# A change to a kernel

A Trainium2 kernel in raw Bass. Each change is traced through the code before it is run; then its result is given, and at the end why.

## The inputs

From the reference program:

~~~python
D_MODEL = 1024
BATCH = 1
SEQ = 256
DEPTH = 4
N_MIXERS = 3
N_CONV_LAYERS = (DEPTH + 2) // 3
N_POOL_LAYERS = (DEPTH + 1) // 3
N_ATTN_LAYERS = DEPTH // 3
CONV_WIDTH = 3
POOL_WINDOWS = (2, 4, 8, 16)
N_POOL_GROUPS = len(POOL_WINDOWS)
POOL_GROUP_CH = D_MODEL // N_POOL_GROUPS
HEAD_DIM = 128
N_HEADS = D_MODEL // (2 * HEAD_DIM)
Q_BLOCK = 128
NUM_BUCKETS = 32
MAX_DISTANCE = 128
D_FF = ((8 * D_MODEL // 3 + 255) // 256) * 256
EPS = 1e-6
DEPTH_2 = 2
D_MIX = D_MODEL
ATT_HEAD_DIM = 64
ATT_WIDTH = D_MIX // 2
ATT_HEADS = ATT_WIDTH // ATT_HEAD_DIM
DILATED_GROUPS = ((128, 1), (512, 4), (2048, 16))
ROPE_THETA = 500000.0
ROPE_DIM = ATT_HEAD_DIM // 4
MLSTM_WIDTH = D_MIX - ATT_WIDTH
MLSTM_HEADS = 4
MLSTM_HEAD_DIM = MLSTM_WIDTH // MLSTM_HEADS
MLSTM_CHUNK = 64
CONV_WIDTH_2 = 5
N_GATES = 4
IN_WIDTH = 3 * ATT_WIDTH + 4 * MLSTM_WIDTH + N_GATES * MLSTM_HEADS
D_FF_2 = ((8 * D_MODEL // 3 + 127) // 128) * 128
N_NORMS = 6
NORM_EPS = 1e-6
NEG_BIG = -1e30
def setup_inputs(seed=0):
    out = dict(first_inputs(seed))
    for name, value in second_inputs(seed + 1).items():
        if name != "x":
            out[name + "_2"] = value
    return out
def setup_inputs(seed=0):
    import zlib
    import numpy as np
    out = dict(_drawn_inputs(seed))
    spreads = {}
    factors = {'conv_b_2': 8.0}
    for name, (base, spread) in spreads.items():
        noise = np.random.default_rng([zlib.crc32(name.encode()), seed]).standard_normal(out[name].shape)
        drawn = base * np.exp(spread * noise) if base else spread * noise
        out[name] = __import__('jax').numpy.asarray(drawn.astype(out[name].dtype))
    for name, factor in factors.items():
        out[name] = (out[name] * factor).astype(out[name].dtype)
    return out
~~~

## The kernel

This version passes the check below. Parts that the changes do not touch are left out, as marked.

~~~python
from contextlib import ExitStack
import numpy as np
import concourse.bass as bass
from concourse import mybir
F32 = mybir.dt.float32
F32R = mybir.dt.float32r
ALU = mybir.AluOpType
ACT = mybir.ActivationFunctionType
AX = mybir.AxisListType
P = 128
S = 256
H = S // P
D = 1024
KC = D // P
FF = 2816
W = 256
# ... lines 17 to 75 left out
    at, cols, parts = {}, 0, []
    for name, a in t.items():
        a = np.asarray(a, np.float32).reshape(P, -1)
        at[name] = (cols, a.shape[1])
# ... lines 80 to 92 left out
def plan_stages():
    kinds = ["conv", "ffn", "pool", "ffn", "attn", "ffn", "conv", "ffn",
             "ffn", "mix", "ffn", "ffn", "mix", "ffn"]
    stages, u0 = [], 0
    for n, kind in enumerate(kinds):
        st = {"kind": kind, "n": n, "u0": u0, "half": n >= 8 and kind == "ffn"}
# ... lines 99 to 119 left out
    loads, slots, before, last = [], [], [], [None] * (HI_RING + 1)
    for st in stages:
# ... lines 122 to 133 left out
class Seen:
    def __init__(self):
        self.n = {}
    def next(self, sem, k=1):
        self.n[sem.name] = self.n.get(sem.name, 0) + k
        return self.n[sem.name]
    def skip(self, sem, k):
        self.n[sem.name] = self.n.get(sem.name, 0) + k
    def now(self, sem):
        return self.n.get(sem.name, 0)
def build(nc, a, tab_at, tables, out, only=None):
    stages, total_units = plan_stages()
    hi_slot, hi_before, loaded_at = plan_units(stages)
    if only:
        stages = stages[:only]
# ... lines 149 to 153 left out
    def chunks(ap):
        return ap.rearrange("(c p) n -> p c n", p=P)
# ... lines 156 to 166 left out
    with ctx:
        def sb(name, shape, dt=F32, scope=ctx):
            return scope.enter_context(nc.sbuf_tensor(name, shape, dt))
        def sem(name):
            return ctx.enter_context(nc.semaphore(name))
# ... lines 172 to 176 left out
        Y = sb("Y", [P, H, D])
# ... lines 178 to 211 left out
        with ExitStack() as g:
            pool_y = sb("pool_y", [P, H, D], scope=g)
            sb("below_windows", [P, D], scope=g)
            windows = sb("windows", [P, H, 4, S], scope=g)
            pool_scale = sb("pool_scale", [P, D], scope=g)
        with ExitStack() as g:
            qT = sb("qT", [P, KC, S], scope=g)
            kT = sb("kT", [P, KC, S], scope=g)
            v_tok = sb("v_tok", [P, H, D], scope=g)
# ... lines 221 to 223 left out
            subln = sb("subln", [P, W], scope=g)
# ... lines 225 to 234 left out
        with ExitStack() as g:
            mqk = sb("mqk", [P, 8, S], scope=g)
            v_ext = sb("v_ext", [P, H, 4, 130], scope=g)
            out_gate = sb("out_gate", [P, H, 512], scope=g)
            with ExitStack() as early:
# ... lines 240 to 247 stand in the diff
            rope_c = sb("rope_c", [P, 2, S], scope=g)
            rope_s = sb("rope_s", [P, 2, S], scope=g)
# ... lines 250 to 260 stand in the diff
            gates = sb("gates", [P, H, 2, 2, 4], scope=g)
            f_abs = sb("f_abs", [P, H, 2, 4], scope=g)
            f_exp = sb("f_exp", [P, H, 2, 4], scope=g)
            f_ln = sb("f_ln", [P, H, 2, 4], scope=g)
            logf = sb("logf", [P, H, 2, 4], scope=g)
            cum = sb("cum", [P, H, 2, 4], scope=g)
            src = sb("src", [P, H, 2, 4], scope=g)
            decay = sb("decay", [P, 2, 4, S + P], scope=g)
# ... lines 269 to 274 stand in the diff
            cell_sum = sb("cell_sum", [P, 8], scope=g)
            cell_mean = sb("cell_mean", [P, 8], scope=g)
            cell_rstd = sb("cell_rstd", [P, 8], scope=g)
            a_prob = [sb(f"a_prob{i}", [P, H, S], scope=g) for i in range(3)]
            run_src = a_prob[0][0:4, :, :]
# ... lines 280 to 291 stand in the diff
        def pair(b):
            return psum[:, b, :].rearrange("p (c n) -> p c n", c=2)
        def acc(h):
            return psum[:, 2 * h:2 * h + 2, :].rearrange("p b n -> p (b n)")
# ... lines 296 to 312 left out
        in_read = sem("in_read")
# ... lines 314 to 325 left out
        pool_step = sem("pool_step")
        start_done = sem("start_done")
        bias_copied = sem("bias_copied")
# ... lines 329 to 334 stand in the diff
        lg_done = sem("lg_done")
        mx_ready = sem("mx_ready")
        ex_ready = sem("ex_ready")
# ... lines 338 to 346 left out
        wg_ready = sem("wg_ready")
# ... lines 348 to 356 left out
        rope_done = sem("rope_done")
# ... lines 358 to 370 left out
        def _(sp):
            def load(u, source):
                if u >= LO_RING:
                    sp.wait_ge(unit_used, u - LO_RING + 1)
                dst = raw[u % LO_RING][:].rearrange("p (c n) -> p c n", c=source.shape[1])
                sp.dma_start(dst, source).then_inc(raw_loaded[u % LO_RING], 16)
# ... lines 377 to 452 left out
            for h in range(H):
                sp.wait_ge(x_ready, 2 * H * (len(stages) - 1) + 2 * (h + 1))
# ... lines 455 to 457 left out
        def _(pe):
# ... lines 459 to 474 left out
            def arriving_rows(u, dst, h, ks, first, last):
                hi, lo = [w.rearrange("p (k n) -> p k n", k=len(ks))
                          for w in (w_hi[hi_slot[u]][:], w_lo[u % LO_RING][:])]
                rows = slice(h * P, (h + 1) * P)
# ... lines 479 to 492 left out
            def token_half(u, b, h, within=None):
                hi, lo = unit_there(u, KC)
                rows = slice(h * P, (h + 1) * P)
# ... lines 496 to 508 left out
            def pair_part(u, b, h, within=None):
                hi, lo = unit_there(u + b, KC // 2)
                rows = slice(h * P, (h + 1) * P)
# ... lines 512 to 540 left out
            def out_half(u, x_hi, x_lo, h, first, last, between=None):
                hi, lo = unit_there(u, 2)
                rows = slice(h * P, (h + 1) * P)
# ... lines 544 to 585 left out
            def ffn(u):
                def part(i, b, h, rows_come=False, low_last=False):
                    v = block_units(u, i)[b]
                    dst = bank(4 + 2 * (i % 2) + h)
                    rows = slice(h * P, (h + 1) * P)
# ... lines 591 to 666 left out
            def pool(u):
# ... lines 668 to 692 left out
                for h in range(H):
                    rows = slice(h * P, (h + 1) * P)
# ... lines 695 to 707 left out
            def attn(u):
                b_in, b_at = seen.now(in_read), seen.now(at_ready)
                def logits(hd):
                    if hd:
                        pe.wait_ge(mx_ready, seen.next(mx_ready, 2))
                    pe.wait_ge(in_read, b_in + ATTN_UNITS.index(("k", hd)) + 1)
# ... lines 714 to 744 left out
                for n in range(3, 12):
                    pe.wait_ge(in_read, b_in + n - 1)
# ... lines 747 to 778 left out
            def mix(u):
                b_in, b_rope, b_at, b_head, b_num, b_mx = (seen.now(s) for s in (
                    in_read, rope_done, at_ready, head_ready, num_read, mx_ready))
                def gate_rows(h, part):
                    G = pair(7)[0:16, :, :]
                    rows = slice(h * P, (h + 1) * P)
                    for k in range(part * KC // 2, (part + 1) * KC // 2):
                        pe.matmul(G[:, :, rows], wg_hi[:, k, :], xT[:, k, :, rows], start=k == 0, stop=False,
                                  skip_group_check=True)
# ... lines 788 to 797 left out
                pe.wait_ge(wg_ready, seen.next(wg_ready))
# ... lines 799 to 825 left out
                def rotate(n):
                    pe.wait_ge(in_read, b_in + n + 3)
                    if n >= 2:
                        pe.wait_ge(rope_done, b_rope + n - 1)
                    pe.matmul(bank((3, 7)[n % 2]), rot[:], rope[n % 2].rearrange("p c n -> p (c n)"),
                              start=True, stop=True).then_inc(rope_rot, 1)
                def key_query(hd):
                    if hd % 2 == 0:
                        pe.wait_ge(conv_out, seen.next(conv_out, 2))
                    for s in range(2):
                        mm = pe.matmul(pair(6)[:, s, :], mqk[:, 4 + hd, s * P:(s + 1) * P],
                                       mqk[:, hd, :], start=True, stop=True)
                    mm.then_inc(kq_done, 1)
                def sums(n):
# ... lines 840 to 843 left out
                    if n == 4:
                        pe.wait_ge(in_read, b_in + 12)
                    full, part = (0, 1) if d == 0 else (1, 0)
                    for h in range(H):
                        dst = bank(3 if n < 7 else 7)[:, h * 130:h * 130 + 130]
                        two = h == (1 if d == 0 else 0)
                        mm = pe.matmul(dst, wmat[n % 2][:, h * P:(h + 1) * P], v_ext[:, full, hd, :],
                                       start=True, stop=not two)
                        if two:
                            mm = pe.matmul(dst, wmat[n % 2][:, S:S + P], v_ext[:, part, hd, :],
                                           start=False, stop=True)
                    mm.then_inc(num_done, 1)
# ... lines 856 to 867 stand in the diff
                    if hd:
                        pe.wait_ge(at_ready, b_at + hd)
                    if hd == 7:
                        pe.wait_ge(in_read, b_in + 13)
                    for k in range(2):
                        for h in range(H):
                            mm = pe.transpose(pair(1 if hd < 7 else 4)[:, k, h * P:(h + 1) * P],
                                              a_prob[hd % 3][:, h, k * P:(k + 1) * P], ident[:])
                    mm.then_inc(at_done, 1)
                def head_out(hd):
                    pe.wait_ge(at_ready, b_at + hd + 1)
                    if hd in (2, 4):
                        pe.wait_ge(head_ready, b_head + hd // 2)
                    if hd == 4:
# ... lines 882 to 891 stand in the diff
                        if h == 0:
                            pe.wait_ge(in_read, b_in + max(n - 1, 2))
                        return feature_half(u + n, 4 + n % 2, h)
                    if n % 2 == 0:
                        pe.wait_ge(in_read, b_in + (9 + h if n == 10 else 11 + h))
# ... lines 897 to 957 left out
            pe.transpose(bank(7)[:, P:P + 16], rows_b[:], ident[0:16, 0:16]).then_inc(start_done, 1)
            for st in stages:
                {"ffn": ffn, "conv": conv, "pool": pool, "attn": attn, "mix": mix}[st["kind"]](st["u0"])
                if st["n"] == 0:
                    pe.wait_ge(bias_loaded, seen.next(bias_loaded, 16 * 2))
                    pe.matmul(bank(7)[0:4, :], relb[:], hot[:], start=True, stop=True).then_inc(start_done, 1)
        @block.scalar
        def _(act):
# ... lines 966 to 968 left out
            def copy(dst, source, **kw):
                return act.activation(dst, source, ACT.Copy, **kw)
            def split(u):
# ... lines 972 to 974 left out
                copy(w_hi[hi_slot[u]][:], raw[u % LO_RING][:]).then_inc(hi_ready, 1)
# ... lines 976 to 981 left out
            def load_gain(dst, st, which, loaded):
                g = norm_gain(st, which).rearrange("(a n) -> a n", a=1)
                act.dma_start(dst[:], g.broadcast_to([P, D])).then_inc(loaded, 16)
# ... lines 985 to 990 left out
            def transposed(h):
                for b in range(2):
                    act.wait_ge(xnT_done, seen.next(xnT_done))
                    copy(xT_hi[:, 4 * b:4 * b + 4, h * P:(h + 1) * P],
                         bank(2 * h + b).rearrange("p (k n) -> p k n", k=4)).then_inc(xt_hi, 1)
            def ffn(st):
# ... lines 997 to 999 left out
                for i in range(FFN_STEPS):
# ... lines 1001 to 1016 left out
                    copy(h_hi[h_slot(i)][:], h_turned[:]).then_inc(hh_ready, 1)
                    advance(min(second + 7, end + 2))
                seen.skip(prod_ready, 2 * FFN_STEPS)
            def conv(st):
                u = st["u0"]
                seen.skip(pads_ready, 1)
                for i in range(D // W):
# ... lines 1024 to 1026 left out
                    copy(gate[:], psum[:, 4:6, 0:W] if i == 0 else pair(4)).then_inc(gate_ready, 1)
                    advance(u + CONV_WITHIN[i])
                    if i == 0:
                        act.wait_ge(prodT_done, seen.next(prodT_done))
                        copy(u_pad[:, :, 1:1 + S], pair(4)).then_inc(u_ready, 1)
                    act.wait_ge(full_ready, seen.next(full_ready))
                    copy(h_hi[i % H_BUFFERS][:], h_full[:]).then_inc(hh_ready, 1)
                seen.skip(prod_ready, 1)
            def pool(st):
                advance(st["u0"] + 3)
                for g in range(4):
                    act.wait_ge(xnT_done, seen.next(xnT_done))
                    copy(xT_hi[:, 2 * g:2 * g + 2, :], pair(4 + g)).then_inc(xt_hi, 1)
                if st is not stages[-1]:
                    load_gain(gain_pre, stages[st["n"] + 1], 0, gain_pre_loaded)
            def attn(st):
# ... lines 1043 to 1050 left out
                def turned(hd):
                    act.wait_ge(at_done, seen.next(at_done))
                    copy(aT[hd % 2][:], pair(0 if hd < 3 else 6)).then_inc(at_ready, 1)
# ... lines 1054 to 1061 left out
                def high_part(hd):
                    act.wait_ge(xnT_done, seen.next(xnT_done))
                    copy(xT_hi[:, 2 * hd:2 * hd + 2, :], pair(4 + hd % 2)).then_inc(xt_hi, 1)
# ... lines 1065 to 1067 left out
                for n in range(12):
# ... lines 1069 to 1081 left out
                    e.then_inc(in_read, 1)
# ... lines 1083 to 1102 left out
            def mix(st):
# ... lines 1104 to 1106 left out
                b_in, b_conv = seen.now(in_read), seen.now(conv_sum)
# ... lines 1108 to 1114 left out
                def decays(n):
# ... lines 1116 to 1119 left out
                    for cols, s in ((slice(0, S), full), (slice(S, S + P), part)):
# ... lines 1121 to 1129 left out
                def heads_result(j):
                    act.wait_ge(pv_done, seen.next(pv_done, 2))
                    copy(out_hi[:, j, :], psum[:, 2, 0:S]).then_inc(xt_hi, 1)
                def pair_result(n, h):
                    part, c = MIX_UNITS[n]
# ... lines 1135 to 1141 stand in the diff
                def turned(hd):
                    act.wait_ge(at_done, seen.next(at_done))
                    copy(a_probT[hd % 2][:], pair(1 if hd < 7 else 4)).then_inc(at_ready, 1)
                advance(u + 3)
                for n in range(14):
# ... lines 1147 to 1153 left out
                    b = pair(4 + n % 2)
# ... lines 1155 to 1159 left out
                    elif part in ("aq", "ak"):
                        if n >= 4:
                            act.wait_ge(rope_done, seen.next(rope_done))
                        e = copy(rope[(n - 2) % 2], b)
# ... lines 1164 to 1170 left out
                    if 2 <= n < 10:
                        e.then_inc(in_read, 1)
                    if n == 1:
                        act.wait_ge(g_done, seen.next(g_done))
                        copy(gate_parts, pair(7)[0:16, :, :]).then_inc(gate_copied, 1)
                    if n in MIX_CONV_UNITS:
                        act.wait_ge(in_read, b_in + n + 1)
# ... lines 1178 to 1203 left out
                act.wait_ge(in_read, seen.next(in_read, 14))
# ... lines 1205 to 1207 left out
                copy(out_hi[:, 3, :], psum[:, 5, 0:S]).then_inc(xt_hi, 1)
                advance(u + 18)
                for b in range(2):
                    act.wait_ge(xnT_done, seen.next(xnT_done))
                    copy(xT_hi[:, 4 + 2 * b:6 + 2 * b, :], pair(6 + b)).then_inc(xt_hi, 1)
# ... lines 1213 to 1275 left out
        def _(dve):
            seen = Seen()
            cursor = [0]
            def link(ins):
                ins.then_inc(dve_step, 1)
                dve.wait_ge(dve_step, seen.next(dve_step))
            def f32(ap):
                return ap.bitcast(F32)
            def split(u):
                dve.wait_ge(hi_ready, u + 1)
                dve.tensor_tensor(w_lo[u % LO_RING][:], raw[u % LO_RING][:], f32(w_hi[hi_slot[u]][:]),
                                  ALU.subtract).then_inc(lo_ready, 1)
# ... lines 1288 to 1293 left out
            def scaled_rows(h):
                if h == 0:
                    dve.wait_ge(gain_pre_loaded, seen.next(gain_pre_loaded, 16))
                for b in range(2):
                    c = slice(b * 512, (b + 1) * 512)
                    dve.tensor_tensor(Y[:, h, c], X[:, h, c], gain_pre[:, c], ALU.mult).then_inc(xn_ready, 1)
# ... lines 1300 to 1307 left out
            def transposed(h):
                for b in range(2):
                    dve.wait_ge(xt_hi, seen.next(xt_hi))
                    cols = slice(h * P, (h + 1) * P)
                    dve.tensor_tensor(xT_lo[:, 4 * b:4 * b + 4, cols],
                                      bank(2 * h + b).rearrange("p (k n) -> p k n", k=4),
                                      f32(xT_hi[:, 4 * b:4 * b + 4, cols]), ALU.subtract).then_inc(xt_ready, 1)
            def low_of_h(i, source):
                dve.wait_ge(hh_ready, seen.next(hh_ready))
                i = h_slot(i)
                dve.tensor_tensor(h_lo[i][:], source, f32(h_hi[i][:]), ALU.subtract).then_inc(h_ready, 1)
            def turn_product(products):
                dve.wait_ge(prod_ready, products)
                rows = prod.rearrange("p h (c n) -> p h c n", c=2)
                cols = h_turned[:].rearrange("p c (h n) -> p h c n", h=H)
                for i in range(4):
                    for j in range(4):
                        ins = dve.transpose(cols[32 * j:32 * j + 32, :, :, 32 * i:32 * i + 32],
                                            rows[32 * i:32 * i + 32, :, :, 32 * j:32 * j + 32])
                ins.then_inc(hT_ready, 1)
# ... lines 1328 to 1347 left out
            def depthwise(dst, other, source, taps, width, k0, t0=0):
                for t in range(t0, width):
                    to = dst if (width - 1 - t) % 2 == 0 else other
                    frm = other if to is dst else dst
                    for c in range(2):
                        tap = taps(t, k0 + c)
                        x = source[:, c, t:t + S]
                        if t == 0:
                            ins = dve.tensor_scalar(to[:, c, :], x, tap, None, ALU.mult)
                        else:
                            ins = dve.scalar_tensor_tensor(out=to[:, c, :], in0=x, scalar=tap, in1=frm[:, c, :],
# ... lines 1359 to 1362 left out
            def conv(st):
# ... lines 1364 to 1368 left out
                for i in range(D // W):
# ... lines 1370 to 1373 left out
                    if i == 0:
                        dve.tensor_tensor(prod[:], gate[:], psum[:, 4:6, W:2 * W], ALU.mult).then_inc(prod_ready, 1)
                        advance(u + CONV_WITHIN[i])
                    else:
                        dve.tensor_tensor(u_pad[:, :, 1:1 + S], gate[:], pair(5), ALU.mult).then_inc(u_ready, 1)
# ... lines 1379 to 1382 left out
                    dve.tensor_tensor(h_full[:], conv_a[:], pair(6 + i % 2), ALU.mult).then_inc(full_ready, 1)
                    low_of_h(i, h_full[:])
            def pool(st):
                advance(st["u0"] + 3)
                dve.wait_ge(mixer_loaded, seen.next(mixer_loaded, 16 * 2))
                for g in range(4):
                    dve.wait_ge(xt_hi, seen.next(xt_hi))
                    c = slice(2 * g, 2 * g + 2)
                    dve.tensor_tensor(xT_lo[:, c, :], pair(4 + g), f32(xT_hi[:, c, :]),
                                      ALU.subtract).then_inc(xt_ready, 1)
            def attn(st):
# ... lines 1394 to 1397 left out
                dve.tensor_tensor_reduce(lam_prod2[:], lam_in[:, 2, :], lam_in[:, 3, :], 1.0, 0.0,
                                         ALU.mult, ALU.add, lam[:, 1:2]).then_inc(lam_dot, 1)
# ... lines 1400 to 1403 left out
                def logits(p):
# ... lines 1405 to 1408 left out
                    for h in range(H):
                        ins = dve.tensor_tensor_reduce(b[:, h, :], pair(6 + p % 2)[:, h, :], bias[:, p // 2, h, :],
                                                       -1.0, 3e38, ALU.add, ALU.min, neg_max[:, p % 4, h:h + 1])
                    ins.then_inc(mx_ready, 1)
                def weights(hd):
# ... lines 1414 to 1417 left out
                    for h in range(H):
                        ins = dve.tensor_scalar(probs[e][:, h, :], probs[e][:, h, :], coef[:, hd % 2, 1, h:h + 1],
                                                None, ALU.mult)
                    link(ins)
                    for h in range(H):
                        ins = dve.scalar_tensor_tensor(out=probs[p][:, h, :], in0=probs[p][:, h, :],
                                                       scalar=coef[:, hd % 2, 0, h:h + 1], in1=probs[e][:, h, :],
                                                       op0=ALU.mult, op1=ALU.add)
                    ins.then_inc(a_ready, 1)
                def output(hd):
                    dve.wait_ge(ors_ready, seen.next(ors_ready))
                    for h in range(H):
                        ins = dve.scalar_tensor_tensor(out=Y[:, h, hd * W:(hd + 1) * W],
# ... lines 1431 to 1433 left out
                    ins.then_inc(o_ready, 1)
                def low_part(hd):
                    dve.wait_ge(xt_hi, seen.next(xt_hi))
                    c = slice(2 * hd, 2 * hd + 2)
                    dve.tensor_tensor(xT_lo[:, c, :], pair(4 + hd % 2), f32(xT_hi[:, c, :]),
                                      ALU.subtract).then_inc(xt_ready, 1)
# ... lines 1440 to 1458 left out
                output(3)
                advance(u + 17)
                low_part(3)
# ... lines 1462 to 1469 stand in the diff
                b_in, b_rope, b_g, b_step = (seen.now(s) for s in (in_read, rope_done, g_act, g_step))
                scale_k = float(P) ** -0.5
                def taps(t, k):
                    return small[:, c0 + t * KC + k:c0 + t * KC + k + 1]
                def logs():
                    dve.wait_ge(g_done, seen.next(g_done, 2))
                    for h in range(H):
                        ins = dve.tensor_tensor(gates[:, h].rearrange("p d k n -> p (d k n)"),
                                                bank(0)[:, 16 * h:16 * h + 16], gbias[:], ALU.add)
                    link(ins)
# ... lines 1480 to 1483 left out
                    dve.tensor_scalar(f_exp[:], f_exp[:], 1.0, None, ALU.add).then_inc(g_in, 1)
                    link(dve.tensor_scalar(f_abs[:], f_pre, 0.0, None, ALU.min))
                    dve.wait_ge(g_act, seen.next(g_act))
                    dve.tensor_tensor(logf[:], f_abs[:], f_ln[:], ALU.subtract).then_inc(g_step, 1)
                def sources():
                    dve.wait_ge(g_done, seen.next(g_done))
                    link(dve.tensor_copy(cum[:], bank(6)[:, 0:16].rearrange("p (h d n) -> p h d n", h=H, d=2)))
                    dve.tensor_tensor(src[:], gates[:, :, :, 0, :], cum[:], ALU.subtract).then_inc(g_step, 1)
                def running_maxima():
                    dve.wait_ge(g_done, seen.next(g_done))
                    link(dve.tensor_copy(run_src.rearrange("p d n -> p (d n)"), bank(2)[0:4, :]))
# ... lines 1495 to 1499 left out
                def stabilisers():
                    dve.wait_ge(g_done, seen.next(g_done))
                    dve.tensor_tensor(m_col[:], cum[:], bank(6)[:, 16:32].rearrange("p (h d n) -> p h d n", h=H, d=2),
                                      ALU.add).then_inc(g_in, 1)
                def mask_exponents(d):
# ... lines 1505 to 1508 left out
                    dve.tensor_tensor(decay[:, d, :, S:S + P], other, mask, ALU.add)
                    dve.tensor_tensor(own, own, mask, ALU.add).then_inc(late_added, 1)
# ... lines 1511 to 1517 left out
                def rotary_position(n):
                    dve.wait_ge(rope_rot, seen.next(rope_rot))
                    if n:
                        dve.wait_ge(rope_done, b_rope + n)
                    first = 0 if n % 2 == 0 else 2
                    k = 2 * (n // 2) + 4 * (n % 2)
                    for c in range(2):
                        dve.tensor_tensor(rope_s[:, c, :], bank((3, 7)[n % 2])[:, c * S:(c + 1) * S],
                                          rotary[:, first + 1, :], ALU.mult)
# ... lines 1527 to 1533 stand in the diff
                    if d == 0:
                        dve.wait_ge(kq_done, seen.next(kq_done))
                    b = pair(6)
                    full, part = (0, 1) if d == 0 else (1, 0)
                    other = slice(P, S) if d == 0 else slice(0, P)
                    dve.scalar_tensor_tensor(out=wmat[n % 2][:, 0:S], in0=b[:, full, :], scalar=scale_k,
                                             in1=decay[:, d, hd, 0:S], op0=ALU.mult, op1=ALU.mult)
                    dve.scalar_tensor_tensor(out=wmat[n % 2][:, S:S + P], in0=b[:, part, other], scalar=scale_k,
                                             in1=decay[:, d, hd, S:S + P], op0=ALU.mult,
                                             op1=ALU.mult).then_inc(w_ready, 1)
                def head_cell(n):
# ... lines 1545 to 1548 left out
                    O = bank(3 if n < 7 else 7)[:, 0:260].rearrange("p (h n) -> p h n", h=H)
                    link(dve.tensor_tensor(den_max[:, d, :].unsqueeze(2), O[:, :, P:P + 1],
                                           floor[:, :, d, hd:hd + 1], ALU.max))
                    link(dve.scalar_tensor_tensor(out=den[:, d, :].unsqueeze(2), in0=O[:, :, P:P + 1], scalar=-1.0,
                                                  in1=den_max[:, d, :].unsqueeze(2), op0=ALU.mult, op1=ALU.max))
                    link(dve.reciprocal(den_inv[:, d, :], den[:, d, :]))
                    for h in range(H):
                        dst = cell[:, h, hd * P:(hd + 1) * P]
                        if d == 0:
                            ins = dve.tensor_scalar(dst, O[:, h, 0:P], den_inv[:, d, h:h + 1], None, ALU.mult)
                        else:
                            ins = dve.scalar_tensor_tensor(out=dst, in0=O[:, h, 0:P], scalar=den_inv[:, d, h:h + 1],
                                                           in1=dst, op0=ALU.mult, op1=ALU.add)
                    ins.then_inc(num_read, 1)
                    dve.wait_ge(num_read, seen.next(num_read))
                def attn_logits(hd):
                    dve.wait_ge(lg_done, seen.next(lg_done))
                    if hd >= 3:
                        dve.wait_ge(at_done, seen.next(at_done))
                    if hd == 1:
                        dve.wait_ge(run_stored, seen.next(run_stored, 16))
                    b = a_prob[hd % 3]
                    for h in range(H):
                        ins = dve.tensor_tensor_reduce(b[:, h, :], pair(0)[:, h, :], none[:, h, :], -1.0, 3e38,
                                                       ALU.add, ALU.min, a_max[:, hd % 3, h:h + 1])
                    ins.then_inc(mx_ready, 1)
                def attn_weights(hd):
                    dve.wait_ge(ex_ready, seen.next(ex_ready))
                    b = a_prob[hd % 3]
                    for h in range(H):
                        ins = dve.tensor_tensor_reduce(b[:, h, :], b[:, h, :], count[:, h, :], 1.0, 0.0,
                                                       ALU.mult, ALU.add, a_sum[:, hd % 3, h:h + 1])
                    link(ins)
                    link(dve.reciprocal(a_inv[:, hd % 3, :], a_sum[:, hd % 3, :]))
                    for h in range(H):
                        ins = dve.tensor_scalar(b[:, h, :], b[:, h, :], a_inv[:, hd % 3, h:h + 1], None, ALU.mult)
                    ins.then_inc(a_ready, 1)
                def low_part(c, source):
                    dve.wait_ge(xt_hi, seen.next(xt_hi))
                    dve.tensor_tensor(xT_lo[:, c, :], source, f32(xT_hi[:, c, :]), ALU.subtract).then_inc(xt_ready, 1)
                def low_of_heads(j):
                    dve.wait_ge(xt_hi, seen.next(xt_hi))
                    dve.tensor_tensor(out_lo[:, j, :], psum[:, 2 if j < 3 else 5, 0:S], f32(out_hi[:, j, :]),
                                      ALU.subtract).then_inc(head_ready, 1)
                seen.skip(pads_ready, 1)
                advance(u + 3)
                for n in range(14):
# ... lines 1596 to 1600 left out
                        sources()
                    if n == 3:
                        running_maxima()
# ... lines 1604 to 1618 stand in the diff
                    if n < 13:
                        advance(u + n + 4)
                    if n == 1:
                        logs()
                    elif n == 4:
# ... lines 1624 to 1630 stand in the diff
                low_of_heads(2)
                link(dve.tensor_tensor(cell_sq, cell, cell, ALU.mult))
                dve.tensor_reduce(cell_sum[:], cell_sq.rearrange("p h (d n) -> p h d n", n=P), AX.X,
                                  ALU.add).then_inc(cell_ready, 1)
                dve.wait_ge(g_act, b_g + 4)
                for h in range(H):
                    ins = dve.tensor_tensor(out_gate[:, h, :], out_gate[:, h, :], cell_gain[:], ALU.mult)
                link(ins)
                low_of_heads(3)
                dve.wait_ge(cell_scaled, seen.next(cell_scaled))
                for h in range(H):
                    for hd in range(4):
                        c = slice(hd * P, (hd + 1) * P)
                        ins = dve.scalar_tensor_tensor(out=cell[:, h, c], in0=cell[:, h, c],
                                                       scalar=cell_rstd[:, 4 * h + hd:4 * h + hd + 1],
                                                       in1=out_gate[:, h, c], op0=ALU.mult, op1=ALU.mult)
                ins.then_inc(xn_ready, 1)
                advance(u + 17)
                for b in range(2):
                    low_part(slice(4 + 2 * b, 6 + 2 * b), pair(6 + b))
                advance(u + 18)
                seen.skip(in_read, 14)
                seen.skip(rope_done, 4)
# ... lines 1654 to 1668 left out
            for st in stages:
# ... lines 1670 to 1677 left out
                for h in range(H):
                    for b in range(2):
                        c = slice(b * 512, (b + 1) * 512)
                        if st["kind"] == "pool":
# ... lines 1682 to 1689 left out
                            ins = dve.tensor_tensor(pool_y[:, h, c], Y[:, h, c], gain_post[:, c], ALU.mult)
                        else:
                            dve.wait_ge(ss_ready, seen.next(ss_ready))
                            ins = dve.scalar_tensor_tensor(out=Y[:, h, c], in0=bank(2 * h + b),
# ... lines 1694 to 1696 left out
                    if h == 1 and st["n"] == 0:
                        dve.wait_ge(start_done, seen.next(start_done))
                        dve.tensor_copy(bias_row[:], bank(7)[0:4, :]).then_inc(bias_copied, 1)
                    dve.wait_ge(rstd_ready, seen.next(rstd_ready))
                    scaled = pool_y if st["kind"] == "pool" else Y
                    for b in range(2):
                        c = slice(b * 512, (b + 1) * 512)
                        dve.scalar_tensor_tensor(out=X[:, h, c], in0=scaled[:, h, c], scalar=rstd[:, h:h + 1],
                                                 in1=X[:, h, c], op0=ALU.mult, op1=ALU.add).then_inc(x_ready, 1)
# ... lines 1706 to 1723 left out
        def _(pool):
            seen = Seen()
            def link(ins):
                ins.then_inc(pool_step, 1)
                pool.wait_ge(pool_step, seen.next(pool_step))
            def rstd_of(sums, means, dst, width, signal):
                link(pool.tensor_scalar(means, sums, 1.0 / width, EPS, ALU.mult, ALU.add))
                pool.tensor_tensor(dst, means, minus_half[:, 0:dst.shape[1]], ALU.pow).then_inc(signal, 1)
            def norm(col):
                pool.wait_ge(ss_ready, seen.next(ss_ready))
                link(pool.tensor_scalar(mean[:, col:col + 1], ssum[:, col:col + 1], EPS, None, ALU.add))
                pool.wait_ge(ss_ready, seen.next(ss_ready))
                link(pool.tensor_tensor(mean[:, col:col + 1], mean[:, col:col + 1],
                                        ssum[:, col + 4:col + 5], ALU.add))
# ... lines 1738 to 1741 left out
            def load(dst, source):
                pool.dma_start(dst, source).then_inc(mixer_loaded, 16)
            def table(name, rows=P):
                c0, n = tab_at[name]
                return tables[0:rows, c0:c0 + n]
            def set_margins(st):
                if st["kind"] == "conv":
                    pool.memset(u_pad[:, :, 0:1], 0.0)
                    pool.memset(u_pad[:, :, S + 1:S + 2], 0.0).then_inc(pads_ready, 1)
                elif st["kind"] == "mix":
                    for c in cbuf:
# ... lines 1753 to 1758 stand in the diff
                pool.wait_ge(run_stored, seen.next(run_stored, 16))
                for d in range(2):
                    pool.dma_start(decay[:, d, :, 0:S], bass.AP(run_line.tensor, d * S, [[0, P], [2 * S, 4], [1, S]])
                                   ).then_inc(rows_loaded[d], 16)
            def load_constants(st):
                kind, l = st["kind"], st["layer"]
                if kind == "pool":
                    load(windows[:].rearrange("p h g n -> p (h g n)"), table("windows"))
                    load(pool_scale[:], row(a["pool_scale"][0], D))
                elif kind == "attn":
                    load(subln[:], row(a["attn_subln_g"][0], W))
                    for n, name in enumerate(("lambda_q1", "lambda_k1", "lambda_q2", "lambda_k2")):
                        load(lam_in[:, n, :], row(a[name][0], P))
                    for h in range(H):
# ... lines 1773 to 1781 stand in the diff
                    load(count[:].rearrange("p a n -> p (a n)"), table("count"))
                    load(none[:].rearrange("p a n -> p (a n)"), table("none"))
                    load(cell_gain[:], row(a["mlstm_norm_gain_2"][l], 512))
            link(pool.memset(minus_half[:], -0.5))
            for h in range(H):
                norm(2 + h)
            set_margins(stages[0])
            pool.dma_start(hot[:], tables[0:NB, tab_at["bucket"][0]:tab_at["bucket"][0] + 2 * S]
                           ).then_inc(bias_loaded, 16)
            pool.dma_start(relb[:], a["rel_bias"]).then_inc(bias_loaded, 16)
            for st in stages:
                if st["kind"] == "attn":
                    for hd in range(4):
# ... lines 1795 to 1800 stand in the diff
                new = None if st is stages[-1] else stages[st["n"] + 1]
                order = (0, 1) if new is None else (0, 1, 2, 3) if new["kind"] == "ffn" else (0, 2, 1, 3)
                for col in order:
                    norm(col)
                    if col == 1 and new is not None:
                        set_margins(new)
                if new is not None:
                    if st["n"] == 0:
# ... lines 1809 to 1811 left out
                        for hd in range(4):
                            pool.wait_ge(lo_ready, stages[1]["u0"] + 3 * (hd + 1))
# ... lines 1814 to 1816 left out
                    if st["n"] + 2 < len(stages) and stages[st["n"] + 1]["kind"] == "ffn":
                        pool.wait_ge(lo_ready, stages[st["n"] + 1]["u0"] + QUIET_UNIT)
                        load_constants(stages[st["n"] + 2])
    return nc
_INS = ["x", "norm_g", "conv_w_in", "conv_w", "conv_w_out", "pool_w", "pool_scale", "attn_w_qkv", "attn_w_o",
        "lambda_q1", "lambda_k1", "lambda_q2", "lambda_k2", "attn_subln_g", "rel_bias", "ffn_w_gate", "ffn_w_up",
        "ffn_w_down", "norm_gain_2", "ffn_w_in_2", "ffn_w_out_2", "mix_w_in_2", "conv_w_2", "conv_b_2",
# ... lines 1824 to 1842 left out
~~~

## The check

Each version is built for the chip and then run in the instruction-level simulator with its race detector on. The run must end, and the outputs must be finite and agree with the reference within bounds. A version can fail by a data race, a semaphore race, a deadlock, NaN or inf, wrong values, a read of memory that it has not written, or a refusal by the build. The simulator fills memory that was never written with NaN and refuses most reads of bytes that still belong to an earlier tile.

## Change 1, to the kernel above

~~~diff
--- before.py
+++ after.py
@@ -240,8 +240,9 @@
                 aqk = sb("aqk", [P, 8, S], scope=early)
             out_hi = sb("out_hi", [P, 4, S], F32R, g)
             out_lo = sb("out_lo", [P, 4, S], F32R, g)
-            av = sb("av", [P, H, 512], scope=g)
             cbuf = [sb(f"cbuf{i}", [P, 2, S + 4], scope=g) for i in range(2)]
+            av_wide = sb("av_wide", [P, 4, H, 192], scope=g)
+            av = [av_wide[:, :, h, :].rearrange("p j (a n) -> p j a n", a=3)[:, :, 0:3:2, :] for h in range(H)]
             conv_tmp = sb("conv_tmp", [P, 2, S], scope=g)
             heads_out = sb("heads_out", [P, 4, S], scope=g)
             rope = [heads_out[:, 2 * i:2 * i + 2, :] for i in range(2)]
@@ -250,11 +251,9 @@
             cell_gain = sb("cell_gain", [P, 512], scope=g)
             rotary = sb("rotary", [P, 4, S], scope=g)
             rot = sb("rot", [P, P], scope=g)
-            tri = sb("tri", [P, 3, P], scope=g)
             late = sb("late", [P, 2, P], scope=g)
             count = sb("count", [P, H, S], scope=g)
             none = sb("none", [P, H, S], scope=g)
-            wg = sb("wg", [P, KC, 16], scope=g)
             wg_hi = sb("wg_hi", [P, KC, 16], F32R, g)
             wg_lo = sb("wg_lo", [P, KC, 16], F32R, g)
             gbias = sb("gbias", [P, 16], scope=g)
@@ -269,6 +268,7 @@
             m_col = sb("m_col", [P, H, 2, 4], scope=g)
             floor = sb("floor", [P, H, 2, 4], scope=g)
             wmat = [sb(f"wmat{i}", [P, S + P], scope=g) for i in range(2)]
+            tri = wmat[0][:].rearrange("p (a n) -> p a n", a=3)
             den = sb("den", [P, 2, H], scope=g)
             den_max = sb("den_max", [P, 2, H], scope=g)
             den_inv = sb("den_inv", [P, 2, H], scope=g)
@@ -280,12 +280,14 @@
             run_max = a_prob[1][0:4, :, :]
             gate_parts = a_prob[2][0:16, :, :]
             a_probT = [sb(f"a_probT{i}", [P, 2, S], scope=g) for i in range(2)]
+            wg = a_probT[1][:, 0, 0:KC * 16].rearrange("p (k n) -> p k n", k=KC)
             a_max = sb("a_max", [P, 3, H], scope=g)
             a_sum = sb("a_sum", [P, 3, H], scope=g)
             a_inv = sb("a_inv", [P, 3, H], scope=g)
         prod = h_full
         cell = Y[:, :, 0:512]
         cell_sq = Y[:, :, 512:D]
+        aq_odd = Y[:, :, 512:D].rearrange("p j (c n) -> p j c n", c=2)
         psum = ctx.enter_context(nc.psum_tensor("psum", [P, 8, 512], F32))
         def bank(b):
             return psum[:, b, :]
@@ -329,6 +331,7 @@
         scratch_stored = sem("scratch_stored")
         mixer_loaded = sem("mixer_loaded")
         pads_ready = sem("pads_ready")
+        zeros_ready = sem("zeros_ready")
         y_ready = sem("y_ready")
         lam_dot = sem("lam_dot")
         lam_exp = sem("lam_exp")
@@ -856,12 +859,14 @@
                 def head_logits(hd):
                     if hd:
                         pe.wait_ge(mx_ready, b_mx + hd)
+                    if hd == 0:
+                        pe.wait_ge(zeros_ready, seen.next(zeros_ready))
                     if hd % 4 == 0:
                         pe.wait_ge(rope_done, b_rope + 2 + hd // 2)
-                    r = slice(64 * (hd % 2), 64 * (hd % 2) + 64)
-                    for h in range(H):
-                        mm = pe.matmul(pair(0)[:, h, :], aqk[r, hd // 2, h * P:(h + 1) * P],
-                                       aqk[r, 4 + hd // 2, :], start=True, stop=True)
+                    for h in range(H):
+                        rows = slice(h * P, (h + 1) * P)
+                        q = aq_odd[:, hd // 4, hd // 2 % 2, rows] if hd % 2 else aqk[:, hd // 2, rows]
+                        mm = pe.matmul(pair(0)[:, h, :], q, aqk[:, 4 + hd // 2, :], start=True, stop=True)
                     mm.then_inc(lg_done, 1)
                 def turn_weights(hd):
                     pe.wait_ge(a_ready, seen.next(a_ready))
@@ -882,10 +887,11 @@
                         pe.wait_ge(in_read, b_in + 12)
                     elif hd == 6:
                         pe.wait_ge(in_read, b_in + 14)
-                    r0 = 64 * (hd % 2)
+                    beside = slice(64 * (hd % 2), 64 * (hd % 2) + P)
                     for k in range(2):
-                        mm = pe.matmul(psum[r0:r0 + 64, 2 if hd < 6 else 5, 0:S], av[:, k, hd * 64:(hd + 1) * 64],
-                                       a_probT[hd % 2][:, k, :], start=k == 0, stop=k == 1)
+                        mm = pe.matmul(psum[:, 2 if hd < 6 else 5, 0:S], av_wide[:, hd // 2, k, beside],
+                                       a_probT[hd % 2][:, k, :], start=hd % 2 == 0 and k == 0,
+                                       stop=hd % 2 == 1 and k == 1, skip_group_check=True)
                     mm.then_inc(pv_done, 1)
                 def part_of(n, h):
                     if n < 10:
@@ -1135,7 +1141,8 @@
                     if part == "mo":
                         e = copy(out_gate[:, h, :], bank(4 + h))
                     else:
-                        copy(av[:, h, c * W:(c + 1) * W], bank(4 + h)[:, 0:W])
+                        copy(av[h][:, 2 * c:2 * c + 2],
+                             bank(4 + h)[:, 0:W].rearrange("p (j a n) -> p j a n", j=2, a=2))
                         e = copy(v_ext[:, h, 2 * c:2 * c + 2, 0:P],
                                  bank(4 + h)[:, W:2 * W].rearrange("p (d n) -> p d n", d=2))
                     e.then_inc(in_read, 1)
@@ -1462,8 +1469,8 @@
                 seen.skip(at_done, 2)
             def gate_weights():
                 dve.wait_ge(mixer_loaded, seen.next(mixer_loaded, 16 * MIX_LOADS))
-                link(dve.tensor_copy(wg_hi[:], wg[:]))
-                dve.tensor_tensor(wg_lo[:], wg[:], f32(wg_hi[:]), ALU.subtract).then_inc(wg_ready, 1)
+                link(dve.tensor_copy(wg_hi[:], wg))
+                dve.tensor_tensor(wg_lo[:], wg, f32(wg_hi[:]), ALU.subtract).then_inc(wg_ready, 1)
             def mix(st):
                 u = st["u0"]
                 c0 = CONV_ROWS + st["layer"] * 5 * KC
@@ -1527,7 +1534,12 @@
                     for c in range(2):
                         ins = dve.tensor_tensor(rope_c[:, c, :], rope[n % 2][:, c, :], rotary[:, first, :], ALU.mult)
                     link(ins)
-                    dve.tensor_tensor(aqk[:, k:k + 2, :], rope_c[:], rope_s[:], ALU.add).then_inc(rope_done, 1)
+                    if n % 2:
+                        ins = dve.tensor_tensor(aqk[:, k:k + 2, :], rope_c[:], rope_s[:], ALU.add)
+                    else:
+                        dve.tensor_tensor(aqk[0:64, k:k + 2, :], rope_c[0:64], rope_s[0:64], ALU.add)
+                        ins = dve.tensor_tensor(aq_odd[64:P, n // 2, :, :], rope_c[64:P], rope_s[64:P], ALU.add)
+                    ins.then_inc(rope_done, 1)
                 def weights(n):
                     hd, d = n // 2, n % 2
                     dve.wait_ge(dec_ready, seen.next(dec_ready))
@@ -1604,15 +1616,19 @@
                     if n == 5:
                         stabilisers()
                         attn_weights(0)
+                    if n == 6:
+                        attn_logits(1)
                     if 3 <= n < 7:
                         rotary_position(n - 3)
+                    if n == 6:
+                        attn_weights(1)
                     if 9 <= n < 13:
                         weights(2 * (n - 9))
                     if n >= 10:
                         head_cell(2 * (n - 10) + 1)
                     if 9 <= n < 13:
                         weights(2 * (n - 9) + 1)
-                    if 6 <= n < 13:
+                    if 7 <= n < 13:
                         attn_logits(n - 5)
                     if n in (8, 10):
                         low_of_heads((n - 8) // 2)
@@ -1624,7 +1640,7 @@
                         attn_logits(0)
                         for d in range(2):
                             mask_exponents(d)
-                    if 6 <= n < 13:
+                    if 7 <= n < 13:
                         attn_weights(n - 5)
                     if n in MIX_CONV_UNITS[:-1]:
                         q_or_k_conv(MIX_CONV_UNITS.index(n))
@@ -1753,6 +1769,12 @@
                         pool.memset(c[:, :, 0:2], 0.0)
                         pool.memset(c[:, :, S + 2:S + 4], 0.0)
                     pool.memset(v_ext[:, :, :, P:P + 2], 1.0).then_inc(pads_ready, 1)
+            def zeros_between_heads(st):
+                earlier = sum({"attn": 12, "mix": 14}.get(s["kind"], 0) for s in stages[:st["n"]])
+                pool.wait_ge(in_read, earlier + 3)
+                link(pool.memset(aqk[64:P, 0:4, :], 0.0))
+                link(pool.memset(aq_odd[0:64, :, :, :], 0.0))
+                pool.memset(av_wide[:, :, :, 64:P], 0.0).then_inc(zeros_ready, 1)
             def decay_exponents():
                 pool.wait_ge(g_step, seen.next(g_step, 3))
                 pool.dma_start(run_line, run_max).then_inc(run_stored, 16)
@@ -1773,9 +1795,9 @@
                         load(bias[:, :, h, :], bass.AP(scratch.tensor, S - 1 - h * P,
                                                        [[2 * S, P], [P * (2 * S + 1), 4], [1, S]]))
                 elif kind == "mix":
-                    load(wg[:], chunks(a["mix_w_in_2"][l])[:, :, 3584:3600])
+                    load(wg, chunks(a["mix_w_in_2"][l])[:, :, 3584:3600])
                     load(gbias[:], row(a["gate_bias_2"][l].rearrange("g h -> (g h)"), 16))
-                    load(tri[:].rearrange("p a n -> p (a n)"), table("tri"))
+                    load(wmat[0][:], table("tri"))
                     load(late[:].rearrange("p a n -> p (a n)"), table("late"))
                     load(rotary[:].rearrange("p a n -> p (a n)"), table("rotary"))
                     load(rot[:], table("rot"))
@@ -1795,6 +1817,7 @@
                         pool.wait_ge(osq_ready, seen.next(osq_ready))
                         rstd_of(o_sum[:, hd % 2, :], o_mean[:, hd % 2, :], o_rstd[:, hd % 2, :], W, ors_ready)
                 elif st["kind"] == "mix":
+                    zeros_between_heads(st)
                     decay_exponents()
                     pool.wait_ge(cell_ready, seen.next(cell_ready))
                     rstd_of(cell_sum[:], cell_mean[:], cell_rstd[:], P, cell_scaled)
~~~

### Trace

1. Hunks in order.
- `av` is replaced by `av_wide` [P,4,H,192]; `av[h]` views slots 0 and 2 of three 64-wide slots.
- `tri` and `wg` lose their tensors: `tri` aliases `wmat[0]`, `wg` aliases `a_probT[1][:, 0, 0:128]`.
- `aq_odd` aliases `Y[:, :, 512:D]`, the bytes of `cell_sq`.
- New semaphore `zeros_ready`.
- `head_logits`: waits `zeros_ready` at hd 0, contracts over 128 partitions into bank 0.
- `head_out`: 128-row output in bank 2 or 5, one group per head pair.
- `pair_result` copies into `av[h]`.
- `gate_weights` reads the alias.
- `rotary_position` splits q between `aqk[0:64]` and `aq_odd[64:P]`.
- `attn_logits(1)` and `attn_weights(1)` move earlier within n = 6.
- `zeros_between_heads`: three Pool memsets after an `in_read` wait.
- `load_constants` loads into the aliases.

2. Space. `av_wide` takes 4·2·192·4 = 6144 bytes against 4096 for `av`, +2048; `tri` (1536) and `wg` (512) go, −2048. The net is zero.

3. `av` shapes. `av[h]` is [P,4,2,64]; `av[h][:, 2c:2c+2]` is [P,2,2,64], matching 256 columns of `bank(4+h)` as j=2, a=2, n=64. Head hd sits in columns `hd*64`, so c=0 gives heads 0–3 as (j,a) = (0,0),(0,1),(1,0),(1,1). Even heads land in columns 0:64, odd in 128:192. Both are 3 free dims with partitions on dim 0.

4. `head_out` values. hd 0: `beside` = 0:128 = [v0, zeros]; the output holds v0 rows on partitions 0–63 and zeros on 64–127. hd 1: 64:192 = [zeros, v1], with `start` false. Does it add rather than overwrite? The Trainium skill, "PSUM — Partial Sum Buffer", states that a starting matmul clears the bits of the whole bank on written quadrants and that later matmuls add where bits are set. hd 0, k 0 sets columns 0:256 on all four quadrants. A start elsewhere in the same bank between the two heads would break this. For bank 2, the printed users include `acc(1)`-type outputs and `bank(2)[0:4, :]` of `running_maxima` at n = 3, earlier than any head. For bank 5, `feature_half(u + n, 4 + n % 2, h)` and `bank(4 + h)` are projections, and hd 6 waits `in_read` b_in+14, after all of them. `turn_weights(7)` uses bank 4, `sums` banks 3 and 7. The remaining PE schedule is left out.

5. Bank reuse by even heads. hd 2 now overwrites all 128 partitions; `pe.wait_ge(head_ready, b_head + 1)` follows `low_of_heads(0)`, which reads all of `psum[:, 2, 0:S]` after the ACT copy (`xt_hi`). hd 4 waits b_head+2. `heads_result` waits `pv_done` by 2, so no read falls inside a pair. Closed by those waits.

6. Logits values. n=0 gives k=0, n=2 gives k=2 (q chunks), n=1 and 3 give k=4, 6 (keys, written whole). hd 1: `aq_odd[:, 0, 0]`, chunk 0; hd 3: `[:, 0, 1]`; hd 5: `[:, 1, 0]`, chunk 2 = k 2, c 0; hd 7: `[:, 1, 1]`. Even hd reads `aqk[:, hd//2]` with partitions 64–127 zeroed. The products equal the old 64-row ones provided the keys are finite. DVE inputs `rope_c[64:P]` and `rope_s[64:P]` share a start partition. hd 0 waits `rope_done` b+2, hd 4 waits b+4, covering both writes.

7. Pool wait count. `seen.skip(in_read, 14)` confirms 14 per mix; attn has `range(12)` with an increment each. Stage 9: earlier = 12, wait 15; stage 12: 26, wait 29. Can different increments meet it? In `rotate`, rope copy n+2 is awaited at `b_in + n + 3`, so unit n's increment is number n−1+2 = n+1: two increments precede unit 2, and +3 is unit 2's ACT copy. Who increments units 0 and 1 is left out; `rotate(0)` on PE waits exactly `b_in + 3`, and the next increment is unit 3's ACT copy on the same FIFO queue. Count 3 thus needs units 0, 1, 2.

8. Who held the zeroed bytes before? Y: `normed_rows` writes `Y` and PE transposes it into `xT`; unit 2's projection reads `xT`, so those Y accesses precede `in_read` +3 by a chain. `aqk` lives in scope `early`, and `out_hi`/`out_lo` (2·4096 bytes) reuse its 8192 bytes; their last readers are the previous mix's output projection, stages earlier. Mix-scope tensors may overlay FFN scratch or `h_full`-type buffers; the previous stage's uses of these end before `x_ready`, which precedes unit 2. The memsets write these bytes under the new names before PE reads them, through `zeros_ready`: two `link`s, then the third memset increments.

9. Memsets against concurrent writers. For the q chunks, DVE writes `aqk[0:64]`, `aq_odd[64:P]`; Pool writes `aqk[64:P, 0:4]`, `aq_odd[0:64]`: disjoint partitions. ACT writes `av` columns 0:64 and 128:192, Pool 64:128: disjoint bytes. Swapping `cbuf` ahead of `av_wide` moves only addresses.

10. Later overwrites. `cell_sq` overwrites `aq_odd` after the loop on DVE; `attn_logits(7)` at n = 12 waited `lg_done` of hd 7, the last reader. `cell` uses columns 0:512 only. `out_hi[:, j]` overlays `aqk` chunk j: j=0 is written after `pv_done` 2, beyond logits 0 and 1; chunk 1 is read by hd 2, before `heads_result(1)`. `out_lo[:, j]` overlays key chunk 4+j, read by heads 2j and 2j+1, both earlier than their `pv_done`. In the second mix the q chunks' upper half holds old `out_hi`, zeroed again by the memset.

11. Aliases. `wg`: DVE reads it, increments `wg_ready`; PE waits on it at the top of `mix`; ACT writes `a_probT[1]` only after `at_done` of hd 1. `tri`: read by PE gate cumulation (lines left out) whose `g_done` is awaited in `sources`/`stabilisers` by n = 5; `weights(0)` writes `wmat[0]` at n = 9. The reload for stage 12 is issued during stage 11 after `lo_ready`, after stage 9's PE reads of `wmat[0]` and `a_probT[1]` finished and Pool's norms ran. Ordered.

12. Reordering at n = 6. DVE now waits `lg_done` 2 before `rotary_position(3)`. PE must issue `head_logits(1)` before anything needing `rope_done` b+4, i.e. `head_logits(4)`; it needs only `mx_ready` b+1. `attn_weights(1)` waits `ex_ready` from ACT before the rest of n = 6. `rotary_position(3)` precedes it, so `rope_done` is available. ACT's `rope_done` waits at units 4, 5 need positions 0, 1. `run_stored` needs Pool past `zeros_between_heads` (+3) and `g_step` 3, reached at n = 3. The PE and ACT interleave is left out; no printed line closes a cycle.

13. Weighing. No printed line shows a fault. The possible ones are a cycle from step 12 and a bank start inside a pair from step 4, both in unprinted schedule lines. The riskiest new access is Pool's memset of `aq_odd[0:64]` in `Y`, closed by `pool.wait_ge(in_read, earlier + 3)` before and `zeros_ready` after. The forecast is a pass.

Verdict before the run: it passes the check (chance of passing: 66 in 100).

### Result

The version passed the check.

## Why change 1 passed

A near version failed with a data race:

~~~text
RaceCondition: Serialization hazard (Pool instruction with Q7 core 0 writing SBUF partitions 64-79 then Pool instruction with Q7 core 4 writing SBUF partitions 64-79): the earlier instruction is Pool instruction #163 and engine Pool is only synchronized with Pool instructions through #162 when the current instruction issues; two Q7 cores both reading, or both writing, the same 16 SBUF partitions at the same time can corrupt data and hang the Pool engine (seen on trn2 hardware). Make the Pool engine wait for the earlier instruction's completion before it issues the current one.
Earlier instruction:
[cut]
~~~

From that version to this one:

~~~diff
--- before.py
+++ after.py
@@ -1773,6 +1773,6 @@
                 earlier = sum({"attn": 12, "mix": 14}.get(s["kind"], 0) for s in stages[:st["n"]])
                 pool.wait_ge(in_read, earlier + 3)
-                pool.memset(aqk[64:P, 0:4, :], 0.0)
-                pool.memset(aq_odd[0:64, :, :, :], 0.0)
+                link(pool.memset(aqk[64:P, 0:4, :], 0.0))
+                link(pool.memset(aq_odd[0:64, :, :, :], 0.0))
                 pool.memset(av_wide[:, :, :, 64:P], 0.0).then_inc(zeros_ready, 1)
             def decay_exponents():
~~~

The change could most easily have broken inside `zeros_between_heads`, where three Pool memsets follow each other on partitions 64:128, 0:64 and 0:128.

The deciding rule comes from the message: two Q7 cores both writing the same 16 SBUF partitions at once can corrupt data and hang the engine, so Pool must wait for the earlier instruction's completion. The rule is stated per partition, not per byte, so disjoint tensors or columns do not help.

In the near version the first two memsets had no `link`. The message names core 0 and then core 4 on partitions 64-79. The pair is likely `pool.memset(aqk[64:P, 0:4, :], 0.0)`, which starts at partition 64, and `pool.memset(av_wide[:, :, :, 64:P], 0.0)`, which spans all partitions. The middle memset touches only 0:64.

`link` increments `pool_step` on completion and waits for it, so each memset finishes before the next issues and `zeros_ready` covers all three.

The Trainium skill, "GPSIMD Engine Reference", states that consecutive Pool instructions are no barrier between cores. The unlinked memsets in `set_margins` all span 128 partitions, so likely one core serves each group in order. Neither version was run on a chip.

The trace in hindsight. Step 8 came nearest: it noted "two `link`s, then the third memset increments", but only as ordering toward PE through `zeros_ready`. The hazard between the Pool memsets themselves was never examined. Step 9 compared Pool only with DVE and ACT, and step 13 named the memset of `aq_odd[0:64]` in `Y` as the riskiest access, closed by `in_read` and `zeros_ready`. Steps 4, 7, 11 and 12 rested on left-out PE and ACT lines. Step 8 inferred from the `early` scope that `out_hi` and `out_lo` overlay `aqk`, and step 10 built on that. The pass settles, for the simulator, the doubts about a wait cycle at n = 6 and a bank start inside a head pair.

To carry over. When a change adds consecutive Pool instructions that start at different partitions, check every pair whose partition ranges overlap for a completion wait between them, even where the tensors and bytes are disjoint.
